# A change to a kernel

A Trainium2 kernel in raw Bass. Each change is traced through the code before it is run; then its result is given, and at the end why.

## The inputs

From the reference program:

~~~python
D_MODEL = 1024
BATCH = 1
SEQ = 1024
DEPTH = 1
D_MIX = D_MODEL
NSA_HEADS = 8
NSA_KV_HEADS = 2
NSA_HEAD_DIM = 64
NSA_WIDTH = NSA_HEADS * NSA_HEAD_DIM
NSA_KV_WIDTH = NSA_KV_HEADS * NSA_HEAD_DIM
CMP_LEN = 32
CMP_STRIDE = 16
CMP_HIDDEN = 2 * NSA_HEAD_DIM
SLC_BLOCK = 64
SLC_TOPN = 16
WINDOW = 512
Q_BLOCK = 128
HG_HEADS = 4
HG_KEY_DIM = 128
HG_VAL_DIM = 128
HG_WIDTH = HG_HEADS * HG_VAL_DIM
HG_CHUNK = 64
ROPE_THETA = 500000.0
ROT_DIM = NSA_HEAD_DIM // 4
D_FF = 4 * D_MODEL
EPS = 1e-6
NEG = -1e30
IN_SPLITS = (NSA_WIDTH, NSA_KV_WIDTH, NSA_KV_WIDTH, NSA_KV_WIDTH, NSA_KV_WIDTH,
             NSA_KV_WIDTH, NSA_KV_WIDTH, NSA_HEADS * 3,
             HG_HEADS * HG_KEY_DIM, HG_HEADS * HG_KEY_DIM, HG_WIDTH, HG_WIDTH)
D_IN = sum(IN_SPLITS)
kernel_name = 'hymba_nsa_hgrn2_block'
_drawn_inputs = setup_inputs
def setup_inputs(seed: int = 0) -> dict:
    key = jax.random.key(seed)
    ks = jax.random.split(key, 18)
    f32 = jnp.float32
    def w(k, shape, fan_in):
        return jax.random.normal(k, shape, f32) * fan_in ** -0.5
    def gain(k, shape):
        return 1.0 + 0.02 * jax.random.normal(k, shape, f32)
    L = DEPTH
    return {
        'x': jax.random.normal(ks[0], (BATCH, SEQ, D_MODEL), f32),
        'attn_norm': gain(ks[1], (L, D_MODEL)),
        'w_in': w(ks[2], (L, D_MODEL, D_IN), D_MODEL),
        'q_norm': gain(ks[3], (L, NSA_HEAD_DIM)),
        'k_norm': gain(ks[4], (L, NSA_HEAD_DIM)),
        'cmp_pe_k': 0.02 * jax.random.normal(ks[5], (L, CMP_LEN, NSA_HEAD_DIM), f32),
        'cmp_w1_k': w(ks[6], (L, CMP_LEN * NSA_HEAD_DIM, CMP_HIDDEN), CMP_LEN * NSA_HEAD_DIM),
        'cmp_w2_k': w(ks[7], (L, CMP_HIDDEN, NSA_HEAD_DIM), CMP_HIDDEN),
        'cmp_pe_v': 0.02 * jax.random.normal(ks[8], (L, CMP_LEN, NSA_HEAD_DIM), f32),
        'cmp_w1_v': w(ks[9], (L, CMP_LEN * NSA_HEAD_DIM, CMP_HIDDEN), CMP_LEN * NSA_HEAD_DIM),
        'cmp_w2_v': w(ks[10], (L, CMP_HIDDEN, NSA_HEAD_DIM), CMP_HIDDEN),
        'nsa_out_norm': gain(ks[11], (L, NSA_WIDTH)),
        'hgrn_lb': 0.5 * jax.random.normal(ks[12], (L + 1, HG_HEADS * HG_KEY_DIM), f32),
        'hgrn_out_norm': gain(ks[13], (L, HG_VAL_DIM)),
        'w_out': w(ks[14], (L, D_MIX, D_MODEL), D_MIX),
        'mlp_norm': gain(ks[15], (L, D_MODEL)),
        'w_mlp_in': w(ks[16], (L, D_MODEL, D_FF), D_MODEL),
        'w_mlp_out': w(ks[17], (L, D_FF, D_MODEL), D_FF),
    }
def setup_inputs(seed=0):
    import zlib
    import numpy as np
    out = dict(_drawn_inputs(seed))
    spreads = {}
    factors = {'attn_norm': 3.052,
     'q_norm': 7.249,
     'k_norm': 8.0,
     'cmp_pe_k': 47.903,
     'nsa_out_norm': 36.96,
     'hgrn_out_norm': 7.829,
     'mlp_norm': 11.148,
     'cmp_pe_v': 8.0}
    for name, (base, spread) in spreads.items():
        noise = np.random.default_rng([zlib.crc32(name.encode()), seed]).standard_normal(out[name].shape)
        drawn = base * np.exp(spread * noise) if base else spread * noise
        out[name] = __import__('jax').numpy.asarray(drawn.astype(out[name].dtype))
    for name, factor in factors.items():
        out[name] = (out[name] * factor).astype(out[name].dtype)
    return out
~~~

## The kernel

This version passes the check below. Parts that the changes do not touch are left out, as marked.

~~~python
import numpy as np
import concourse.bass as bass
from concourse import mybir
F32 = mybir.dt.float32
F32R = mybir.dt.float32r
BF16 = mybir.dt.bfloat16
I32 = mybir.dt.int32
ALU = mybir.AluOpType
ACT = mybir.ActivationFunctionType
AX = mybir.AxisListType.X
P = 128
S = 1024
D = 1024
NT = S // P
KC = D // P
NH, NG, DK = 8, 2, 64
HPG = NH // NG
CMP_LEN, CMP_STRIDE = 32, 16
NCMP = (S - CMP_LEN) // CMP_STRIDE + 1
NCP = NCMP + 1
CMP_STEPS = CMP_LEN // 2
WIN_T = 512 // P
HH = 4
FF = 4096
BW = 512
EPS = 1e-6
NEG = -1e30
Q0, KC0, VC0, KS0, VS0, KW0, VW0, GT0 = 0, 512, 640, 768, 896, 1024, 1152, 1280
NSAW = 1304
HQ0, HI0 = NSAW, NSAW + 1024
NHEADCOL = KW0 // DK + NG
TAIL = NSAW - 2 * BW
LEVELS = [64, 32, 16, 8, 4, 2, 1]
NF = FF // BW
def as_bf16(a):
    return np.ascontiguousarray((a.view(np.uint32) >> 16).astype(np.uint16))
# ... lines 37 to 60 left out
    def __init__(self, sem):
        self.sem, self.base, self.n = sem, 0, 0
    def mark(self, ins):
        self.n += 1
        return ins.then_inc(self.sem, 1)
    def now(self):
        return self.base + self.n
    def wait(self, eng):
        eng.wait_ge(self.sem, self.now())
    def enter(self, trip, per):
        self.start, self.per = self.base + self.n, per
        self.base, self.n = trip * per + self.start, 0
    def leave(self, trips):
        assert self.n == self.per, (self.n, self.per)
        self.base, self.n = self.start + trips * self.per, 0
class Items:
# ... lines 77 to 116 left out
    def place(self):
        last = [-1] * S_BANKS
        self.banks, self.before = [], []
        for j, (kind, _, _, tiles) in enumerate(self.items):
            choices = [[b] for b in range(S_BANKS)] if len(tiles) <= 4 else [[b, b + 1] for b in range(S_BANKS - 1)]
            mine = min(choices, key=lambda c: (any(self.output_near(last[b], j) for b in c), max(last[b] for b in c)))
            self.banks.append(mine)
            self.before.append([last[b] for b in mine if last[b] >= 0])
            for b in mine:
                last[b] = j
    def output_near(self, u, j):
        near = u >= 0 and self.items[u][0] == "cmp" and j < u + AHEAD + 3
        return near
    def pair(self, j):
        hh, k = divmod(j, self.per_head)
        return NT * hh + (k - 1) // 2
    def pair_end(self, n):
        return (NT + 1) * (n // NT) + 2 + n % NT
    def _prep(self, hh):
        self.prep[hh] = [len(self.groups), len(self.groups) + 1]
        for half in range(2):
            self.groups.append(dict(item=None, hh=hh, half=half, n=4))
PREP_AT = 9
PT_SLOTS = 10
P_SLOTS = 4
AHEAD = 3
S_BANKS = 4
T_BANK = 4
O_BANK = 6
D_SLOTS, E_SLOTS, X_SLOTS = 4, 3, 4
A_BANKS = (0, 1, 5, 6)
def program(nc, x, attn_norm, w_in, q_norm, k_norm, cmp_pe_k, cmp_w1_k, cmp_w2_k, cmp_pe_v, cmp_w1_v,
# ... lines 149 to 152 left out
    def sb(name, shape, dt, offset=None):
        if offset is None:
            n = 2 if dt == BF16 else 4
            for k in shape[1:]:
                n *= k
            n = (n + 31) // 32 * 32
            offset = at["small"]
            at["small"] += n
        return nc.alloc_sbuf_tensor_at(name, list(shape), dt, offset=base + offset)
    HT_H = sb("hT_high", [P, KC, S], F32R, 0)
    HT_L = sb("hT_low", [P, KC, S], F32R, 32768)
    RING = 4
# ... lines 165 to 167 left out
    NSA_AT, FM_AT, HV_AT = 90112, 131840, 164608
# ... lines 169 to 181 left out
    KS_H = sb("k_high", [P, 2, NG, S], F32R, 0)
    KS_L = sb("k_low", [P, 2, NG, S], F32R, 16384)
    QT = sb("q_stack", [P, 2, S], F32R, 32768)
# ... lines 185 to 193 left out
    hK0 = sb("hgrn_k0", [P, BW], F32, 22528)
    hX = sb("hgrn_kq", [P, X_SLOTS, BW], F32, 24576)
    hD = sb("hgrn_diff", [P, D_SLOTS, BW], F32, 32768)
    tree = sb("tree_masks", [P, len(LEVELS) + 1, P], I32, 40960)
    hA = sb("hgrn_A", [P, BW], F32, 45056)
    hQe = sb("hgrn_qe", [P, BW], F32, 47104)
    hKd = sb("hgrn_kend", [P, BW], F32, 49152)
    hKT = sb("hgrn_kendT", [P, BW], F32, 51200)
    hst = sb("hgrn_state", [P, BW], F32, 53248)
    hDe = sb("hgrn_dend", [P, BW], F32, 55296)
    hEe = sb("hgrn_eend", [P, 2, BW], F32, 57344)
    hone = sb("hgrn_reset", [P, 2 * BW], F32, 61440)
    x1 = sb("x1", [P, NT, D], F32, FM_AT)
    row2 = sb("mixed_rows", [P, 2, D], F32, 197376)
    h1_H = sb("hidden_high", [P, 4, S], F32R, NSA_AT)
    h1_L = sb("hidden_low", [P, 4, S], F32R, NSA_AT + 16384)
    relu = sb("relu", [P, 4, BW], F32, HV_AT)
    relu2 = sb("relu_squared", [P, 4, BW], F32, HV_AT + 8192)
    junk2 = sb("squares2", [P, 2, D], F32, HV_AT + 16384)
    gain2 = sb("mlp_gain", [P, D], F32, HV_AT + 24576)
    rope = sb("rope", [P, NT, 16], F32)
    eye = sb("eye", [P, P], F32)
    qg = sb("q_gain", [P, DK], F32)
    kg = sb("k_gain", [P, DK], F32)
    gates = sb("gates", [P, NT, 24], F32)
    valid = sb("valid", [P, NT], F32)
    ssq, rs_a, rs_t, rstd = (sb(n, [P, 64], F32) for n in ("sums_of_squares", "rsqrt_a", "rsqrt_t", "rstd"))
    eps = sb("eps", [P, 1], F32)
    pe_sb = sb("pe_rows", [CMP_STEPS, 2, P], F32, 197376)
    lb_rows = sb("lb_rows", [2 * HH, P], F32, 197376 + 1024)
    negmax = sb("negmax", [P, 34], F32, 63488)
    rsums = sb("row_sums", [P, 2, NT, 2], F32, 63648)
    coef = sb("coef", [P, 2, NT, 2], F32, 63776)
    cmx = sb("cmp_max", [P, 3, NT], F32, 63904)
    cbias = sb("cmp_bias", [P, 2], F32)
    lb = sb("lb", [P, 6, HH], F32)
    w2 = sb("cmp_w2", [P, 2, 2, DK], F32)
    kc_H = sb("cmp_k_high", [P, NG, NCP], F32R)
    kc_L = sb("cmp_k_low", [P, NG, NCP], F32R)
    vc = sb("cmp_v", [P, 2, NG, DK], F32)
    assert base + at["small"] <= nc.sbuf_usable_end, (base, at["small"], nc.sbuf_usable_end)
    ps = nc.alloc_psum_tensor("ps", [P, 8, BW], F32)
    ps_bf = None
    def sem(name):
        return nc.alloc_semaphore(name)
    x_loaded = [sem(f"x_loaded{t}") for t in range(NT)]
    c_loaded = sem("constants_loaded")
    pool_set = sem("pool_set")
    w_loaded = [sem(f"w_loaded{i}") for i in range(RING)]
    w_highs = sem("w_highs")
    w_split = sem("w_split")
    w_used = sem("w_used")
    sums_ready = sem("sums_ready")
    logs_ready = sem("logs_ready")
    root_ready = sem("root_ready")
    norm_step = sem("norm_step")
    rows_ready = sem("rows_ready")
    rowsT_done = sem("rowsT_done")
    rows_high = sem("rows_high")
    rows_low = sem("rows_low")
# ... lines 254 to 313 left out
    mix_step = sem("mix_step")
    res_out = sem("residual_out")
    wo_full = sem("w_out_full")
    sum2_ready = sem("sum2_ready")
    m1_full = sem("hidden_full")
    m1_out = sem("hidden_out")
# ... lines 320 to 325 left out
    NCONST = 12
    def stand_alone(eng):
        eng.sem_inc(waits_passed[eng is nc.vector])
    chunk_no = {"sp": 0, "pool": 0, "pe": 0}
    def load_chunk(eng, n, j, src, width=BW, first=False):
        if not first:
            eng.wait_ge(w_split, n + j - RING + 1)
        eng.dma_start(w_raw[:, j % RING, 0:width], src).then_inc(w_loaded[j % RING], 16)
    def split_chunk(eng, n, n4, j, width=BW, first=False):
        s = j % RING
        eng.wait_ge(w_loaded[s], (n4 + j // RING + 1) * 16)
        if not first:
            eng.wait_ge(w_used, n + j - RING + 1)
        stand_alone(eng)
        eng.tensor_copy(w_high[:, s, 0:width], w_raw[:, s, 0:width]).then_inc(w_highs, 1)
        eng.wait_ge(w_highs, n + j + 1)
        eng.tensor_tensor(w_low[:, s, 0:width], w_raw[:, s, 0:width],
                          w_high[:, s, 0:width].bitcast(F32), ALU.subtract).then_inc(w_split, 1)
    def three_passes(out_ap, a_hl, b_hl, first, last):
        ins = None
        for n, (i, j) in enumerate(((0, 0), (0, 1), (1, 0))):
            ins = nc.tensor.matmul(out_ap, a_hl[i], b_hl[j], start=first and n == 0, stop=last and n == 2)
        return ins
    def chunk_signals(ins, b, k, full):
        if b == 7:
            ins.then_inc(w_used, 1)
        elif k == KC - 1:
            ins.then_inc(full, 1)
    def rows_chunk(pe, n, j, width, full, bank_free=None):
        s, k = j % RING, j % KC
        pe.wait_ge(w_split, n + j + 1)
        for t in range(NT):
            if k == 0 and bank_free is not None:
                bank_free(t)
            a = [h[:, k, t * P:(t + 1) * P] for h in (HT_H, HT_L)]
            b = [w[:, s, 0:width] for w in (w_high, w_low)]
            chunk_signals(three_passes(ps[:, t, 0:width], a, b, k == 0, k == KC - 1), t, k, full)
    def cols_chunk(pe, n, j, full, bank_free=None):
        s, k = j % RING, j % KC
        pe.wait_ge(w_split, n + j + 1)
        for b in range(8):
            c, half = divmod(b, 2)
            if k == 0 and bank_free is not None:
                bank_free(b)
            a = [w[:, s, c * P:(c + 1) * P] for w in (w_high, w_low)]
            r = [h[:, k, half * BW:(half + 1) * BW] for h in (HT_H, HT_L)]
            chunk_signals(three_passes(ps[:, b, :], a, r, k == 0, k == KC - 1), b, k, full)
    def transpose_rows(pe, r, t, src):
        pe.wait_ge(rows_ready, NT * r + t + 1)
        for j in range(2):
            n = 2 * t + j
            if n >= 4:
                pe.wait_ge(rows_low, 16 * r + n - 3)
            for q in range(4):
                c = 4 * j + q
                ins = nc.tensor.transpose(ps[:, n % 4, q * P:(q + 1) * P], src[:, t % 2, c * P:(c + 1) * P], eye[:])
            ins.then_inc(rowsT_done, 1)
    def hT_slice(h, j, t):
        return h[:, 4 * j:4 * j + 4, t * P:(t + 1) * P]
    def bank4(b):
        return ps[:, b, :].rearrange("p (q c) -> p q c", q=4)
    def high_half(act, r, n, j, t):
        act.wait_ge(rowsT_done, 16 * r + n + 1)
        nc.scalar.activation(hT_slice(HT_H, j, t), bank4(n % 4), ACT.Copy).then_inc(rows_high, 1)
    def low_half(dve, r, n, j, t):
        dve.wait_ge(rows_high, 16 * r + n + 1)
        nc.vector.tensor_tensor(hT_slice(HT_L, j, t), bank4(n % 4), hT_slice(HT_H, j, t).bitcast(F32),
                                ALU.subtract).then_inc(rows_low, 1)
    def high_rows(act, r, t):
        for j in range(2):
            high_half(act, r, 2 * t + j, j, t)
    def low_rows(dve, r, t):
        for j in range(2):
            low_half(dve, r, 2 * t + j, j, t)
# ... lines 400 to 402 left out
    head_bufs = [b[:, :, 0:NHEADCOL] for b in (hsum, hrs_a, hrs_t, hrstd)]
    def cols_of(a, b):
        return [x[:, a:b] for x in norm_bufs]
    def root_act(act, bufs, width):
        sums, _, log, root = bufs
        n = roots["act"] = roots["act"] + 1
        act.activation(log, sums, ACT.Ln, bias=eps[:, 0:1], scale=1.0 / width).then_inc(logs_ready, 1)
        act.wait_ge(logs_ready, n)
        act.activation(root, log, ACT.Exp, scale=-0.5).then_inc(root_ready, 1)
    def root_dve(dve, bufs, width):
        n = roots["dve"] = roots["dve"] + 1
        dve.wait_ge(root_ready, n)
        sums, a, t, r = bufs
        vnorm.mark(dve.tensor_scalar(a, sums, 1.0 / width, EPS, ALU.mult, ALU.add))
        vnorm.mark(dve.tensor_tensor(t, r, r, ALU.mult))
        vnorm.wait(dve)
        vnorm.mark(dve.tensor_tensor(t, t, a, ALU.mult))
        vnorm.wait(dve)
        vnorm.mark(dve.tensor_scalar(t, t, -0.5, 1.5, ALU.mult, ALU.add))
        vnorm.wait(dve)
        vnorm.mark(dve.tensor_tensor(r, r, t, ALU.mult))
        vnorm.wait(dve)
    hid2 = nsa[:, 0, KC0:KC0 + 2 * P]
    hid_e = nsa[:, 1, KC0:KC0 + P].rearrange("p (g n) -> p g n", g=NG)[:, :, 0:NCMP]
    CW = NCMP + 2
    hid_all = [ps[:, 5 + kv, 0:NG * CW].rearrange("p (g n) -> p g n", g=NG) for kv in range(2)]
    hid_ps = [h[:, :, 0:NCMP] for h in hid_all]
    def pair_tokens(eng_copy, kv, b):
        for g in range(NG):
            for a in range(2):
                eng_copy(pairs[a * DK:(a + 1) * DK, kv, g, b * BW // 2:(b + 1) * BW // 2],
                         ps[g * DK:(g + 1) * DK, 1 + 2 * kv + b, a:BW:2]).then_inc(tok_pairs[b], 1)
    it = Items()
    def key_stack(tensor, m):
        return tensor[:, m // 4, (m // 2) % 2, (m % 2) * BW:(m % 2 + 1) * BW]
    def stack_half(pe, m, slot, half):
        for q in range(4):
            ins = nc.tensor.transpose(ps[:, T_BANK + m % 2, q * P:(q + 1) * P],
                                      stage[:, slot, 4 * half + q, :, :].rearrange("p a d -> p (a d)"), eye[:])
        ins.then_inc(t_full, 1)
    def scores_view(j):
        w = len(it.items[j][3]) * P
        b = it.banks[j]
        return ps[:, b[0], 0:w] if w <= BW else ps[:, b[0]:b[0] + 2, 0:w // 2]
    def pt_free(eng, m, ib):
        n = it.groups[m]["ptn"] - PT_SLOTS
        if n >= 0:
            old = [u for u in it.groups if u.get("ptn") == n][0]
            eng.wait_ge(pv_done, ib + (old["item"] + 1))
    def tree_halves(ap, b):
        v = ap.rearrange("p (n c) -> p n c", c=2 * b)
        return v[:, :, 0:b], v[:, :, b:2 * b]
    def per_head(ap):
        return ap.rearrange("p (h t) -> p h t", h=HH)
# ... lines 457 to 461 left out
    W_OUT_AT = 8 * len(blocks)
    MLP_AT = W_OUT_AT + 16
    with nc.Block() as block:
        @block.sync
        def _(sp):
# ... lines 467 to 486 left out
            for blk in range(2):
                for k in range(KC):
                    if blk == 0 and k == RING:
                        sp.wait_ge(st_ready, NT + 1)
                        for t in range(NT):
                            sp.dma_start(x1[:, t, :], x[0, t * P:(t + 1) * P, :]).then_inc(x2_loaded, 16)
                    load_chunk(sp, W_OUT_AT, blk * KC + k, w_out[0, k * P:(k + 1) * P, blk * BW:(blk + 1) * BW])
            sp.wait_ge(rows_ready, 2 * NT)
            sp.dma_start(gain2[:], mlp_norm[0].partition_broadcast(P)).then_inc(g2_loaded, 16)
            with sp.Fori(0, NF) as i:
                for j in range(KC):
# ... lines 498 to 502 left out
            for t in range(NT):
                sp.wait_ge(res_out, 16 * (NF + 1) - NT + t + 1)
                sp.dma_start(out[0, t * P:(t + 1) * P, :], x1[:, t, :]).then_inc(out_sent, 16)
            sp.wait_ge(out_sent, 16 * NT)
        @block.gpsimd
        def _(pool):
# ... lines 509 to 517 left out
            def stage_head(n, slot, src):
                pool.tensor_copy(stage[:, slot, :, :, :], src.unsqueeze(2).to_broadcast([P, NT, 2, DK])).then_inc(stage_ready, 1)
# ... lines 520 to 537 left out
            for n in range(4):
                f2 = fm[:, 1, 2 * n:2 * n + 2, :, :].rearrange("p c h t -> p (c h t)")
                pool.tensor_scalar(hk[:, 2 * n:2 * n + 2, :].rearrange("p c x -> p (c x)"), f2, -1.0, 1.0,
                                   ALU.mult, ALU.add).then_inc(k_done, 1)
            pool.wait_ge(bc_done, 4)
            with pool.Fori(0, NT) as c:
# ... lines 544 to 565 left out
        def _(act):
# ... lines 567 to 576 left out
            for g in range(2):
                for t in range(4 * g, 4 * g + 4):
                    act.wait_ge(x_loaded[t], 16)
                    act.activation(junk[:, t % 2, :], x_in[:, t, :], ACT.Square, accum_out=ssq[:, t:t + 1])\
                        .then_inc(sums_ready, 1)
                    act.wait_ge(sums_ready, t + 1)
                root_act(act, cols_of(4 * g, 4 * g + 4), D)
                if g:
# ... lines 585 to 588 left out
            def evacuate(b, blk, dst, func=ACT.Copy):
                if b < 7:
                    act.wait_ge(proj_full, blk * 7 + b + 1)
                else:
                    act.wait_ge(w_used, (blk + 1) * KC)
                act.activation(dst, ps[:, b, 0:dst.shape[-1]] if len(dst.shape) == 2 else
                               ps[:, b, :].rearrange("p (c t) -> p c t", t=P), func).then_inc(proj_out, 1)
# ... lines 596 to 600 left out
            for t in range(NT):
                if t >= 2:
                    act.wait_ge(sq_summed, t - 1)
                else:
                    act.wait_ge(proj_out, 24)
                act.activation(sq[:, t % 2, :], nsa[:, t, 0:NHEADCOL * DK], ACT.Square).then_inc(sq_ready, 1)
            act.activation(gates[:, :, :], nsa[:, :, GT0:NSAW], ACT.Sigmoid).then_inc(gates_done, 1)
            act.wait_ge(sq_summed, NT)
# ... lines 609 to 642 left out
            def att_act(g, pr):
                i = g * 2 + pr
                tb, ab, ib = i * len(it.groups) + 8, i * it.n_act + 8, i * len(it.items)
                def prep(hh):
                    for half, m in enumerate(it.prep[hh]):
                        act.wait_ge(t_full, tb + (m + 1))
                        act.activation(QT[:, hh, half * BW:(half + 1) * BW], ps[:, T_BANK + m % 2, :], ACT.Copy).then_inc(t_act, 1)
                def exponentials(j):
                    kind, hh, t, tiles = it.items[j]
                    act.wait_ge(max_done, ib + (j + 1))
                    act.wait_ge(t_full, tb + (it.of[j - P_SLOTS][-1] + 1 if j >= P_SLOTS else 0))
                    if kind == "cmp":
                        act.activation(probs[:, j % P_SLOTS, 0:BW], cdiff[:], ACT.Exp).then_inc(exp_done, 1)
# ... lines 656 to 663 left out
                    act.activation(o, sv, ACT.Exp, bias=negmax[:, j:j + 1],
                                   accum_out=rsums[:, hh, t, int(kind == "win"):int(kind == "win") + 1]).then_inc(exp_done, 1)
                prep(0)
                exponentials(0)
# ... lines 668 to 686 left out
            for t in range(NT):
                if t >= 2:
                    act.wait_ge(ysum_ready, t - 1)
                act.activation(junk_mix[t % 2], nsa[:, t, 0:BW], ACT.Square, accum_out=ssq[:, t:t + 1]).then_inc(ysum_ready, 1)
            act.wait_ge(ysum_ready, NT)
            root_act(act, cols_of(0, NT), BW)
            with act.Fori(0, NT) as c:
                bc = fm[:, 1, bass.ds(c, 1), :, :].rearrange("p a h t -> p (a h t)")
                for n, b in enumerate(LEVELS):
                    act.wait_ge(d_ready, c * 7 + (n + 1))
                    if n >= E_SLOTS:
                        act.wait_ge(x_ready, c * 14 + 2 * (n - E_SLOTS + 1))
                    (d1, d2), (e1, e2) = tree_halves(hD[:, n % D_SLOTS, :], b), tree_halves(hE[:, n % E_SLOTS, :], b)
                    act.activation(e2, d2, ACT.Exp).then_inc(e_half, 1)
                    act.activation(e1, d1, ACT.Exp, scale=-1.0).then_inc(e_ready, 1)
                act.wait_ge(st_ready, c + 1)
                act.activation(hK0[:], hk[:, bass.ds(c, 1), :].rearrange("p a x -> p (a x)"), ACT.Copy).then_inc(k0_ready, 1)
                act.wait_ge(de_ready, c + 1)
                act.activation(hEe[:, 1, :], hDe[:], ACT.Exp).then_inc(ee_ready, 1)
                act.activation(hEe[:, 0, :], bc, ACT.Exp).then_inc(eb_ready, 1)
                act.wait_ge(KT_full, c + 1)
                act.activation(hKT[:], ps[:, 3, :], ACT.Copy).then_inc(KT_ready, 1)
                act.wait_ge(st_full, c + 1)
                act.activation(hv[:, 0, bass.ds(c, 1), :].rearrange("p a x -> p (a x)"), ps[:, 2, :], ACT.Copy)\
                    .then_inc(ho_out, 1)
            act.wait_ge(st_ready, NT + 1)
            act.wait_ge(ho_out, NT)
            for g in range(2):
                for t in range(4 * g, 4 * g + 4):
                    for h in range(HH):
                        n = NT + HH * t + h
                        if n >= NT + 2:
                            act.wait_ge(ysum_ready, n - 1)
                        act.activation(junk_mix[n % 2][:, 0:P], hv[:, 0, t, h * P:(h + 1) * P], ACT.Square,
                                       accum_out=ssq[:, n:n + 1]).then_inc(ysum_ready, 1)
                act.wait_ge(ysum_ready, NT + 4 * HH * (g + 1))
                root_act(act, cols_of(NT + 4 * HH * g, NT + 4 * HH * (g + 1)), P)
                for n in range(4 * g, 4 * g + (4 if g == 0 else 12)):
                    high_half(act, 1, n, *divmod(n, NT))
            for g in range(2):
                for t in range(4 * g, 4 * g + 4):
                    act.wait_ge(res_out, NT + t + 1)
                    if t >= 2:
                        act.wait_ge(sum2_ready, t - 1)
                    act.activation(junk2[:, t % 2, :], x1[:, t, :], ACT.Square, accum_out=ssq[:, 48 + t:49 + t]).then_inc(sum2_ready, 1)
                act.wait_ge(sum2_ready, 4 * (g + 1))
                root_act(act, cols_of(48 + 4 * g, 52 + 4 * g), D)
            for t in range(NT):
                high_rows(act, 2, t)
            with act.Fori(0, NF) as i:
                def high(b):
                    act.wait_ge(sqd, i * 8 + (b + 1))
                    c, half = divmod(b, 2)
                    act.activation(h1_H[:, c, half * BW:(half + 1) * BW], relu2[:, b % 4, :], ACT.Copy).then_inc(h_high, 1)
                for b in range(8):
                    if b < 7:
                        act.wait_ge(m1_full, i * 7 + (b + 1))
                    else:
                        act.wait_ge(w_used, i * 16 + (MLP_AT + KC))
                    act.activation(relu[:, b % 4, :], ps[:, b, :], ACT.Relu).then_inc(m1_out, 1)
                    if b:
                        high(b - 1)
                high(7)
        @block.vector
        def _(dve):
            dve.wait_ge(c_loaded, 16 * NCONST)
            def rows(t):
                if t >= 2:
                    dve.wait_ge(rowsT_done, 2 * (t - 1))
                dve.scalar_tensor_tensor(row[:, t % 2, :], x_in[:, t, :], rstd[:, t:t + 1], gain_row[:],
                                         ALU.mult, ALU.mult).then_inc(rows_ready, 1)
            for g in range(2):
                root_dve(dve, cols_of(4 * g, 4 * g + 4), D)
                for t in range(4 * g, 4 * g + 4):
                    rows(t)
                    if t:
                        low_rows(dve, 0, t - 1)
            low_rows(dve, 0, NT - 1)
            for t in range(NT):
                dve.wait_ge(sq_ready, t + 1)
                dve.tensor_reduce(hsum[:, t, 0:NHEADCOL],
                                  sq[:, t % 2, :].rearrange("p (h d) -> p h d", d=DK), AX, ALU.add).then_inc(sq_summed, 1)
            st = Steps(prep_step)
            st.mark(dve.tensor_scalar(qg[:], qg[:], DK ** -0.5, None, ALU.mult))
# ... lines 771 to 774 left out
            with dve.Fori(0, NT) as t:
# ... lines 776 to 788 left out
                for part in range(2):
                    if part == 0:
                        ra, rb = qv[:, :, 0:8], qv[:, :, 8:16]
                        co, si = (rope[:, bass.ds(t, 1), 8 * i:8 * i + 8].to_broadcast([P, NH, 8]) for i in range(2))
                        tm = [rtmp[:, i, 0:64].rearrange("p (h e) -> p h e", e=8) for i in range(4)]
                    else:
                        ra, rb = kv[:, :, :, 0:8], kv[:, :, :, 8:16]
                        co, si = (rope[:, bass.ds(t, 1), 8 * i:8 * i + 8].unsqueeze(1).to_broadcast([P, 3, NG, 8]) for i in range(2))
# ... lines 797 to 800 left out
                    st.mark(dve.tensor_tensor(ra, tm[0], tm[1], ALU.subtract))
                    st.mark(dve.tensor_tensor(rb, tm[2], tm[3], ALU.add))
                st.wait(dve)
            st.leave(NT)
# ... lines 805 to 811 left out
            dve.wait_ge(lb_exp, 1)
            hs.mark(dve.tensor_tensor(lb[:, 4, :], lb[:, 2, :], lb[:, 3, :], ALU.add))
            hs.wait(dve)
            hs.mark(dve.reciprocal(lb[:, 4, :], lb[:, 4, :]))
            hs.wait(dve)
            hs.mark(dve.tensor_tensor(lb[:, 0, :], lb[:, 2, :], lb[:, 4, :], ALU.mult))
            hs.wait(dve)
            hs.mark(dve.tensor_scalar(lb[:, 1, :], lb[:, 0, :], -1.0, 1.0, ALU.mult, ALU.add))
            for kv in range(2):
                dve.wait_ge(tokT_done, 2 * kv + 2)
                pair_tokens(dve.tensor_copy, kv, 1)
            hs.mark(dve.memset(hid2, 0.0))
            for kv in range(2):
# ... lines 825 to 828 left out
                for a in range(2):
                    ins = dve.scalar_tensor_tensor(hid2.rearrange("p (g a n) -> p g a n", g=NG, a=2)[:, :, a, 0:NCMP],
                                                   hid_ps[kv], cbias[:, kv:kv + 1], hid_e, ALU.add, ALU.mult)
                    ins.then_inc(hid_ready, 1) if a else hs.mark(ins)
                if kv == 0:
                    dve.wait_ge(cmp_high, 1)
# ... lines 835 to 844 left out
            def att_dve(g, pr):
                i = g * 2 + pr
                tb, ab, vb, ib = i * len(it.groups) + 8, i * it.n_act + 8, i * it.n_dve + 8, i * len(it.items)
                def prep(hh):
                    for half, m in enumerate(it.prep[hh]):
                        dve.wait_ge(t_act, ab + it.groups[m]["act_after"])
                        q = QT[DK:P, hh, half * BW:(half + 1) * BW]
                        dve.tensor_tensor(q, ps[DK:P, T_BANK + m % 2, :], q.bitcast(F32), ALU.subtract).then_inc(t_dve, 1)
# ... lines 853 to 865 left out
                def finalize(j):
# ... lines 867 to 891 left out
                    o_bank = O_BANK + it.pair(j) % 2
                    at_.mark(dve.scalar_tensor_tensor(y, ps[:, o_bank, 0:DK], coef[:, hh, t, 0:1], y, ALU.mult, ALU.add))
                    at_.wait(dve)
                    dve.scalar_tensor_tensor(y, ps[:, o_bank, DK:2 * DK], coef[:, hh, t, 1:2], y, ALU.mult, ALU.add)\
                        .then_inc(o_free, 1)
                prep(0)
                maximum(0)
                maximum(1)
                for j in range(len(it.items)):
# ... lines 901 to 905 left out
                    if kind == "cmp":
                        dve.wait_ge(exp_done, ib + (j + 1))
                        dve.tensor_reduce(cmx[:, 1, :], probs[:, j % P_SLOTS, 0:BW].rearrange("p (t n) -> p t n", n=NCP),
                                          AX, ALU.add).then_inc(csum_done, 1)
                    for m in it.of[j]:
                        if it.groups[m]["dve"]:
# ... lines 912 to 929 left out
            for n in range(4):
                f2 = fm[:, 1, 2 * n:2 * n + 2, :, :].rearrange("p c h t -> p (c h t)")
                dve.wait_ge(ln_done, n + 1)
                dve.wait_ge(k_done, n + 1)
                dve.tensor_tensor_scan(f2, hone[:], hlf[:, n, :], 0.0, ALU.mult, ALU.add).then_inc(bc_done, 1)
            dve.wait_ge(bc_done, 4)
            dve.wait_ge(t_loaded, 16)
            root_dve(dve, cols_of(0, NT), BW)
            dve.wait_ge(g_loaded, 32)
            sst, mx = Steps(st_step), Steps(mix_step)
            with dve.Fori(0, NT) as c:
# ... lines 941 to 944 left out
                def merge(u):
                    dve.wait_ge(A_full, c * 8 + (u + 1))
                    if u:
                        dve.wait_ge(A_merged, c * 8 + u)
                    stand_alone(dve)
                    dve.copy_predicated(per_head(hA[:]), tree[:, u, :].unsqueeze(1).to_broadcast([P, HH, P]),
                                        per_head(ps[:, A_BANKS[u % len(A_BANKS)], :])).then_inc(A_merged, 1)
                for n, b in enumerate(LEVELS):
                    dve.wait_ge(e_half, c * 7 + (n + 1))
                    if n >= X_SLOTS:
                        dve.wait_ge(A_full, c * 8 + (n - X_SLOTS + 1))
                    x_, e_ = tree_halves(hX[:, n % X_SLOTS, :], b), tree_halves(hE[:, n % E_SLOTS, :], b)
                    dve.tensor_tensor(x_[1], tree_halves(q_c, b)[1], e_[1], ALU.mult).then_inc(x_ready, 1)
                    dve.wait_ge(e_ready, c * 7 + (n + 1))
                    dve.tensor_tensor(x_[0], tree_halves(k_c, b)[0], e_[0], ALU.mult).then_inc(x_ready, 1)
                    if n >= 2:
                        merge(n - 2)
                dve.wait_ge(eb_ready, c + 1)
                dve.tensor_tensor(hQe[:], q_c, hEe[:, 0, :], ALU.mult).then_inc(qe_ready, 1)
                for u in range(5, 8):
                    merge(u)
                gt = hv[:, 1, bass.ds(c, 1), :].rearrange("p a x -> p (a x)")
                mx.mark(dve.tensor_tensor(per_head(gt), per_head(gt), hgain.unsqueeze(1).to_broadcast([P, HH, P]), ALU.mult))
                y = nsa[:, bass.ds(c, 1), 0:BW].rearrange("p a x -> p (a x)")
                mx.mark(dve.scalar_tensor_tensor(y, y, rstd[:, bass.ds(c, 1)], ngain, ALU.mult, ALU.mult))
                dve.wait_ge(st_full, c + 1)
                for h in range(HH):
                    cols = slice(h * P, (h + 1) * P)
                    ins = dve.scalar_tensor_tensor(hst[:, cols], hst[:, cols], hEe[:, 0, (h + 1) * P - 1:(h + 1) * P],
                                                   ps[:, 4, cols], ALU.mult, ALU.add)
                    ins.then_inc(st_ready, 1) if h == HH - 1 else sst.mark(ins)
            sst.leave(NT)
            mx.leave(NT)
            mx.wait(dve)
            for g in range(2):
                root_dve(dve, cols_of(NT + 4 * HH * g, NT + 4 * HH * (g + 1)), P)
                for t in range(4 * g, 4 * g + 4):
                    o = hv[:, 0, t, :]
                    mx.mark(dve.tensor_tensor(per_head(o), per_head(o), rstd[:, NT + HH * t:NT + HH * (t + 1)].unsqueeze(2)
                                              .to_broadcast([P, HH, P]), ALU.mult))
                    low_half(dve, 1, t, 0, t)
                    mx.wait(dve)
                    dve.tensor_tensor(o, o, hv[:, 1, t, :], ALU.mult).then_inc(rows_ready, 1)
            for t in range(NT):
                low_half(dve, 1, NT + t, 1, t)
            def add_banks(full, count, used, half):
                for t in range(NT):
                    if t < 7:
                        dve.wait_ge(full, count + (t + 1))
                    else:
                        dve.wait_ge(w_used, used)
                    xs = x1[:, t, half * BW:(half + 1) * BW]
                    dve.tensor_tensor(xs, ps[:, t, :], xs, ALU.add).then_inc(res_out, 1)
            dve.wait_ge(x2_loaded, 16 * NT)
            for half in range(2):
                add_banks(wo_full, 7 * half, W_OUT_AT + KC * (half + 1), half)
            dve.wait_ge(g2_loaded, 16)
            for g in range(2):
                root_dve(dve, cols_of(48 + 4 * g, 52 + 4 * g), D)
                for t in range(4 * g, 4 * g + 4):
                    if t < 2:
                        dve.wait_ge(rowsT_done, 32)
                    else:
                        dve.wait_ge(rowsT_done, 32 + 2 * (t - 1))
                    dve.scalar_tensor_tensor(row2[:, t % 2, :], x1[:, t, :], rstd[:, 48 + t:49 + t], gain2[:],
                                             ALU.mult, ALU.mult).then_inc(rows_ready, 1)
                    if t:
                        low_rows(dve, 2, t - 1)
            low_rows(dve, 2, NT - 1)
            with dve.Fori(0, NF) as i:
                def low(b):
                    dve.wait_ge(h_high, i * 8 + (b + 1))
                    c, half = divmod(b, 2)
                    cols = slice(half * BW, (half + 1) * BW)
                    dve.tensor_tensor(h1_L[:, c, cols], relu2[:, b % 4, :], h1_H[:, c, cols].bitcast(F32), ALU.subtract)\
                        .then_inc(h_low, 1)
                for b in range(8):
                    dve.wait_ge(m1_out, i * 8 + (b + 1))
                    dve.tensor_tensor(relu2[:, b % 4, :], relu[:, b % 4, :], relu[:, b % 4, :], ALU.mult).then_inc(sqd, 1)
                    if b:
                        low(b - 1)
                low(7)
                for half in range(2):
                    add_banks(m2_full, i * 14 + 7 * half, i * 16 + (MLP_AT + KC + 4 * (half + 1)), half)
        @block.tensor
        def _(pe):
            pe.wait_ge(c_loaded, 16 * NCONST)
            for t in range(NT):
                transpose_rows(pe, 0, t, row)
            def compress_pe(pe):
                pe.wait_ge(proj_out, 40)
                for kv in range(2):
                    nc.tensor.transpose(ps[:, 0, kv * CMP_STEPS:(kv + 1) * CMP_STEPS], pe_sb[:, kv, :],
                                        eye[0:CMP_STEPS, 0:CMP_STEPS])
                nc.tensor.transpose(ps[:, 0, 64:64 + 2 * HH], lb_rows[:], eye[0:2 * HH, 0:2 * HH]).then_inc(smallT, 1)
# ... lines 1040 to 1055 left out
                for kv in range(2):
                    pe.wait_ge(hid_ready, kv + 1)
                    h2 = hid2.rearrange("p (g a n) -> p g a n", g=NG, a=2)
                    if kv == 0:
                        nc.tensor.matmul(ps[:, 0, 0:P].rearrange("p (g n) -> p g n", g=NG), w2[:, 0, :, :].rearrange("p a d -> p (a d)"),
                                         h2[:, :, 0, :], start=True, stop=True).then_inc(cmp_full, 1)
                    else:
                        for g in range(NG):
                            ins = nc.tensor.matmul(ps[:, 7, g * DK:(g + 1) * DK], h2[:, g, :, :].rearrange("p a n -> p (a n)"),
# ... lines 1065 to 1071 left out
            def freed(blk):
                return lambda b: pe.wait_ge(proj_out, (blk - 1) * 8 + (b + 1))
            for pair in range(3):
                if pair == 2:
                    compress_pe(pe)
                with pe.Fori(0, 2) as i:
                    blk = i + (1 + 2 * pair)
                    for j in range(KC):
                        if pair == 1:
                            cols_chunk(pe, blk * KC, j, proj_full, freed(blk))
                        else:
                            rows_chunk(pe, blk * KC, j, BW, proj_full, freed(blk))
            pe.wait_ge(proj_out, 8 * len(blocks))
            for m in range(8):
                n, half = divmod(m, 2)
                if half == 0:
                    pe.wait_ge(stage_ready, n + 1)
# ... lines 1089 to 1095 left out
                def bank_free(m):
                    if m < 2:
                        pe.wait_ge(t_act, ab)
                        pe.wait_ge(t_dve, vb)
                        return
                    u = it.groups[m - 2]
                    if u["act"]:
                        pe.wait_ge(t_act, ab + u["act_after"])
                    if u["dve"]:
                        pe.wait_ge(t_dve, vb + u["dve_after"])
                def prep(hh):
                    pe.wait_ge(stage_ready, i * 2 + (4 + hh + 1))
                    for half, m in enumerate(it.prep[hh]):
                        bank_free(m)
                        stack_half(pe, m, hh, half)
# ... lines 1111 to 1149 left out
                def transposes(j):
                    pe.wait_ge(exp_done, ib + (j + 1))
                    for m in it.of[j]:
                        bank_free(m)
                        u = it.groups[m]
                        for q in range(u["n"]):
                            ins = nc.tensor.transpose(ps[:, T_BANK + m % 2, q * P:(q + 1) * P],
                                                      probs[:, j % P_SLOTS, (u["first"] + q) * P:(u["first"] + q + 1) * P], eye[:])
                        ins.then_inc(t_full, 1)
# ... lines 1159 to 1199 left out
                def product(u, lhs, rhs):
                    for h in range(HH):
                        ins = nc.tensor.matmul(ps[:, A_BANKS[u % len(A_BANKS)], h * P:(h + 1) * P], lhs(h), rhs(h),
                                               start=True, stop=True)
                    ins.then_inc(A_full, 1)
# ... lines 1205 to 1233 left out
            for n in range(2 * NT):
                j, t = divmod(n, NT)
                if j:
                    pe.wait_ge(rows_ready, NT + t + 1)
                if n >= 4:
                    pe.wait_ge(rows_low, 16 + n - 3)
                for q in range(4):
                    src = hv[:, 0, t, q * P:(q + 1) * P] if j else nsa[:, t, q * P:(q + 1) * P]
                    ins = nc.tensor.transpose(ps[:, n % 4, q * P:(q + 1) * P], src, eye[:])
                ins.then_inc(rowsT_done, 1)
            pe.wait_ge(rows_low, 32)
            for j in range(16):
                rows_chunk(pe, W_OUT_AT, j, BW, wo_full,
                           (lambda b: pe.wait_ge(res_out, b + 1)) if j >= KC else None)
            pe.wait_ge(res_out, 16)
            for t in range(NT):
                transpose_rows(pe, 2, t, row2)
            pe.wait_ge(rows_low, 48)
            with pe.Fori(0, NF) as i:
                n = i * 16 + MLP_AT
                for j in range(KC):
                    cols_chunk(pe, n, j, m1_full, lambda b: pe.wait_ge(res_out, i * 16 + (8 + b + 1)))
                for j in range(KC):
                    half, fc = divmod(j, 4)
# ... lines 1258 to 1261 left out
                    for t in range(NT):
                        if fc == 0:
                            if half == 0:
                                pe.wait_ge(m1_out, i * 8 + (t + 1))
                            else:
                                pe.wait_ge(res_out, i * 16 + (16 + t + 1))
                        a = [h[:, fc, t * P:(t + 1) * P] for h in (h1_H, h1_L)]
                        r = [w[:, s_, :] for w in (w_high, w_low)]
# ... lines 1270 to 1274 left out
_INS = ["x", "attn_norm", "w_in", "q_norm", "k_norm", "cmp_pe_k", "cmp_w1_k", "cmp_w2_k", "cmp_pe_v", "cmp_w1_v",
        "cmp_w2_v", "nsa_out_norm", "hgrn_lb", "hgrn_out_norm", "w_out", "mlp_norm", "w_mlp_in", "w_mlp_out"]
def kernel(**inputs):
# ... lines 1278 to 1285 left out
    for name, a in data.items():
        arrays[f"in_{name}_dram"] = a
        args.append(nc.dram_tensor(f"in_{name}_dram", a.shape, _mybir.dt.from_np(a.dtype), kind="ExternalInput").ap())
    out = nc.dram_tensor("out_0_dram", (1, S, D), _mybir.dt.float32, kind="ExternalOutput").ap()
# ... lines 1290 to 1293 left out
~~~

## The check

Each version is built for the chip and then run in the instruction-level simulator with its race detector on. The run must end, and the outputs must be finite and agree with the reference within bounds. A version can fail by a data race, a semaphore race, a deadlock, NaN or inf, wrong values, a read of memory that it has not written, or a refusal by the build. The simulator fills memory that was never written with NaN and refuses most reads of bytes that still belong to an earlier tile. The race detector takes semaphore waits and drains, with what follows from them, as order. Queue order serves between TensorE's matmuls and transposes, except in the row-tile case below; on another engine it does not order a compute instruction's write after an earlier compute instruction's read, whatever the distance. It also counts as data races, when nothing orders them, two engines on one PSUM bank and 32-partition quadrant, reads included; two matmuls from different row tiles of one tiling mode into one bank and quadrant; and two Pool instructions in which different Q7 cores both read or both write the same 16 partitions, the cores being counted from each operand's start partition. A wait on an engine's compute instruction covers its earlier compute instructions. Most reads of SBUF or PSUM bytes last written under another tensor's name are refused, padding included.

## Change 1, to the kernel above

~~~diff
--- before.py
+++ after.py
@@ -218,6 +218,7 @@
     gates = sb("gates", [P, NT, 24], F32)
     valid = sb("valid", [P, NT], F32)
     ssq, rs_a, rs_t, rstd = (sb(n, [P, 64], F32) for n in ("sums_of_squares", "rsqrt_a", "rsqrt_t", "rstd"))
+    ssq2 = sb("sums_of_halves", [P, 2, NT], F32)
     eps = sb("eps", [P, 1], F32)
     pe_sb = sb("pe_rows", [CMP_STEPS, 2, P], F32, 197376)
     lb_rows = sb("lb_rows", [2 * HH, P], F32, 197376 + 1024)
@@ -712,6 +713,8 @@
             act.wait_ge(st_ready, NT + 1)
             act.wait_ge(ho_out, NT)
             for g in range(2):
+                for n in range(4 * g, 4 * g + 4):
+                    high_half(act, 1, n, 0, n)
                 for t in range(4 * g, 4 * g + 4):
                     for h in range(HH):
                         n = NT + HH * t + h
@@ -721,16 +724,20 @@
                                        accum_out=ssq[:, n:n + 1]).then_inc(ysum_ready, 1)
                 act.wait_ge(ysum_ready, NT + 4 * HH * (g + 1))
                 root_act(act, cols_of(NT + 4 * HH * g, NT + 4 * HH * (g + 1)), P)
-                for n in range(4 * g, 4 * g + (4 if g == 0 else 12)):
-                    high_half(act, 1, n, *divmod(n, NT))
-            for g in range(2):
-                for t in range(4 * g, 4 * g + 4):
-                    act.wait_ge(res_out, NT + t + 1)
-                    if t >= 2:
-                        act.wait_ge(sum2_ready, t - 1)
-                    act.activation(junk2[:, t % 2, :], x1[:, t, :], ACT.Square, accum_out=ssq[:, 48 + t:49 + t]).then_inc(sum2_ready, 1)
-                act.wait_ge(sum2_ready, 4 * (g + 1))
-                root_act(act, cols_of(48 + 4 * g, 52 + 4 * g), D)
+            for t in range(NT):
+                high_half(act, 1, NT + t, 1, t)
+            for half in range(2):
+                for t in range(NT):
+                    n = NT * half + t
+                    act.wait_ge(res_out, n + 1)
+                    if n >= 2:
+                        act.wait_ge(sum2_ready, n - 1)
+                    act.activation(junk2[:, t % 2, 0:BW], x1[:, t, half * BW:(half + 1) * BW], ACT.Square,
+                                   accum_out=ssq2[:, half, t:t + 1]).then_inc(sum2_ready, 1)
+                    if half and t % 4 == 3:
+                        g = t // 4
+                        act.wait_ge(sums_ready, NT + g + 1)
+                        root_act(act, cols_of(48 + 4 * g, 52 + 4 * g), D)
             for t in range(NT):
                 high_rows(act, 2, t)
             with act.Fori(0, NF) as i:
@@ -977,12 +984,13 @@
             mx.leave(NT)
             mx.wait(dve)
             for g in range(2):
+                for t in range(4 * g, 4 * g + 4):
+                    low_half(dve, 1, t, 0, t)
                 root_dve(dve, cols_of(NT + 4 * HH * g, NT + 4 * HH * (g + 1)), P)
                 for t in range(4 * g, 4 * g + 4):
                     o = hv[:, 0, t, :]
                     mx.mark(dve.tensor_tensor(per_head(o), per_head(o), rstd[:, NT + HH * t:NT + HH * (t + 1)].unsqueeze(2)
                                               .to_broadcast([P, HH, P]), ALU.mult))
-                    low_half(dve, 1, t, 0, t)
                     mx.wait(dve)
                     dve.tensor_tensor(o, o, hv[:, 1, t, :], ALU.mult).then_inc(rows_ready, 1)
             for t in range(NT):
@@ -1000,16 +1008,19 @@
                 add_banks(wo_full, 7 * half, W_OUT_AT + KC * (half + 1), half)
             dve.wait_ge(g2_loaded, 16)
             for g in range(2):
+                dve.wait_ge(sum2_ready, NT + 4 * (g + 1))
+                four = slice(4 * g, 4 * g + 4)
+                dve.tensor_tensor(ssq[:, 48 + 4 * g:52 + 4 * g], ssq2[:, 0, four], ssq2[:, 1, four], ALU.add).then_inc(sums_ready, 1)
                 root_dve(dve, cols_of(48 + 4 * g, 52 + 4 * g), D)
-                for t in range(4 * g, 4 * g + 4):
-                    if t < 2:
-                        dve.wait_ge(rowsT_done, 32)
-                    else:
-                        dve.wait_ge(rowsT_done, 32 + 2 * (t - 1))
-                    dve.scalar_tensor_tensor(row2[:, t % 2, :], x1[:, t, :], rstd[:, 48 + t:49 + t], gain2[:],
-                                             ALU.mult, ALU.mult).then_inc(rows_ready, 1)
-                    if t:
-                        low_rows(dve, 2, t - 1)
+            for t in range(NT):
+                if t < 2:
+                    dve.wait_ge(rowsT_done, 32)
+                else:
+                    dve.wait_ge(rowsT_done, 32 + 2 * (t - 1))
+                dve.scalar_tensor_tensor(row2[:, t % 2, :], x1[:, t, :], rstd[:, 48 + t:49 + t], gain2[:],
+                                         ALU.mult, ALU.mult).then_inc(rows_ready, 1)
+                if t:
+                    low_rows(dve, 2, t - 1)
             low_rows(dve, 2, NT - 1)
             with dve.Fori(0, NF) as i:
                 def low(b):
~~~

### Trace

1. Hunks in order.
 - `ssq2`, [P, 2, 8] F32, 64 bytes in the small area.
 - ACT mix phase: `high_half(act, 1, n, 0, n)` for four n moves ahead of each group's squares; n = 8..15 follow both groups.
 - ACT residual sums: sixteen half-row squares into `ssq2` and `junk2[..., 0:BW]`, with waits on `res_out` and `sum2_ready`; `root_act` follows a new wait on `sums_ready`.
 - DVE mix phase: four `low_half` calls move ahead of `root_dve`.
 - DVE MLP norm: waits `sum2_ready`, adds the halves into `ssq[:, 48:56]`, increments `sums_ready`, runs both roots; then one loop of eight `row2` rows.

2. Counts of the moved halves. ACT order is n = 0..3, then 4..7, then 8..15, so `rows_high` still goes 17..32 in order of n. DVE order is 0..3, 4..7, 8..15, so `rows_low` does the same. The values in `high_half` (`16 * r + n + 1`) and `low_half` still name the right instruction.

3. Can the new order deadlock? PE transposes n = 0..3 need none of these halves through a printed wait; what precedes them is left out.
 - ACT high 0..3 waits `rowsT_done` 17..20. DVE low 0..3 waits `rows_high` 17..20. PE n = 4 waits `rows_low` 17, n = 7 waits 20.
 - ACT squares and the first root need no DVE result. ACT then waits `rowsT_done` 21..24.
 - DVE passes its first root, issues `rows_ready` 9..12, then waits `rows_high` 21..24, which ACT gives before its second squares.
 - PE n = 8 waits `rows_ready` 9 and `rows_low` 21; n = 11 waits 12 and 24; n = 12 waits `rows_ready` 13 and `rows_low` 25. Low 8, which gives 25, follows DVE's second group, which needs only ACT's second root. ACT reaches that root before high 8.
 The printed lines form no cycle.

4. PSUM banks. Transpose n uses bank n % 4, and n ≥ 4 waits for low n - 4. Low n waits for high n, and high n for transpose n. Bank 0 therefore goes PE, ACT, DVE, PE with a semaphore at each change.

5. Earlier writes over HGRN buffers. `HT_H` chunks 0..3 cover bytes 0..16384, `HT_L` chunks 0..3 cover 32768..49152, where `hD`, `tree`, `hA` and `hQe` lie. Formerly low 0 followed a root; does something still order it after the last `tree` read by `copy_predicated`? ACT waits `st_ready, NT + 1` and `ho_out, NT` before high 0. The last `st_ready` comes after DVE's merges, and a wait on a compute instruction covers its engine's earlier compute instructions. Low 0 waits on `rows_high` from that ACT instruction, so DVE's own reads are covered. PE reads of `hA` and `hQe` are covered by `rowsT_done`, signalled later on the same PE queue. ACT's `hD` reads precede its `ho_out`. Pool's `hD` writes fed those reads.

6. `junk_mix` against the moved writes. Its address is left out. The old order already wrote high 0..3 before the second group's squares, and low 0..3 could run beside them, so scratch touching those columns would have spoilt the old result. Columns of t = 4..7 are newly written ahead of the second group's squares. The printed lines show no overlap.

7. DVE between root and product. `root_dve` ends with `vnorm.wait(dve)`, so `rstd` is settled for the first `mx.mark`. The product into `o` is still followed by `mx.wait(dve)` before the gate multiply. Taking `low_half` from between removes no wait needed there.

8. ACT half sums. n = 0 waits `res_out` 1, n = 7 waits 8, n = 8 waits 9, n = 15 waits 16. `add_banks` increments in half-major order, so `res_out` n + 1 proves `x1[:, t, half]` is written. While ACT reads columns 0..511 of row t, DVE may write 512..1023: disjoint bytes.
 `junk2` slot is t % 2, which equals n % 2. n = 2 waits `sum2_ready` 1, n = 8 waits 7 (n = 6 done), n = 15 waits 14 (n = 13 done). The rewrite is ordered.
 `junk2` lies at HV_AT + 16384 over `hv[:, 1, 0:4]`, and is now written after `res_out` 1 rather than 9. DVE's last `hv[:, 1]` reads come before its first `add_banks`, so `res_out` 1 covers them.

9. The `sums_ready` handshake. The first phase raised it to 8 from ACT, each value awaited by ACT. DVE waits `sum2_ready` 12 (n = 11, half 1, t = 3), adds, gives 9. ACT, after issuing n = 11, waits 9 and runs the root. DVE waits `root_ready`, then `sum2_ready` 16; ACT has moved on to n = 12..15 with no DVE need beyond `res_out` 16, complete already. Then 10, and the second root. Could another increment meet 9? Printed increments are ACT's eight and DVE's two, all ordered, so no other meets it.

10. Operands. `ssq2[:, half, t:t + 1]` is [P, 1], and its eight-element halves sliced by four match `ssq[:, 48:52]`. All lie in SBUF, F32, starting on partition 0. ACT writes each entry before DVE reads it. DVE writes `ssq` 48..55 under that name; the mix phase ends at column 39. DVE's own read in `root_dve` follows `root_ready`, which chains through ACT's `sums_ready` wait to the add. The sum of two half sums equals the row sum up to rounding.

11. The single `row2` loop. `rstd` 48..55 are ready. t = 2 waits `rowsT_done` 34, both transposes of t = 0. PE t = 2 needs `rows_low` 33, given by `low_rows(dve, 2, 0)`, which DVE runs after row 1. ACT enters `high_rows` after its second root, which DVE has already served. Row 7 waits 44, then low 6 and low 7 close. Later `x1` additions follow ACT's reads through `sum2_ready`. No cycle here.

12. Forecast: the riskiest access is the early `HT_L` write over `tree` and its neighbours, closed by ACT's `st_ready, NT + 1` wait passed on through `rows_high`. The early `junk2` write is closed by `res_out`. What remains is the unseen `junk_mix` address and 64 more bytes in the small area. A pass is expected.

Verdict before the run: it passes the check (chance of passing: 88 in 100).

### Result

The version passed the check.

## Why change 1 passed

A near version deadlocked:

~~~text
DeadlockException: Deadlock detected!
simulate(): machine quiescent with 29 timeline(s) still parked — deadlock:
  core 0 I-1213: parked on SemWait { wait: SyncWait { sync_type: semaphore, id: 116, ant_name: Some("w_used"), wait_mode: sem_ge_reg, wait_value: None, wait_reg: Some("Pool_tmp_1173") }, receive_overhead_ns: 8 }
  core 0 I-2283: parked on SemWait { wait: SyncWait { sync_type: semaphore, id: 117, ant_name: Some("sums_ready"), wait_mode: sem_ge_imm, wait_value: Some(10), wait_reg: None }, receive_overhead_ns: 8 }
[cut]
~~~

From that version to this one:

~~~diff
--- before.py
+++ after.py
@@ -1013,13 +1013,13 @@
                 dve.tensor_tensor(ssq[:, 48 + 4 * g:52 + 4 * g], ssq2[:, 0, four], ssq2[:, 1, four], ALU.add).then_inc(sums_ready, 1)
                 root_dve(dve, cols_of(48 + 4 * g, 52 + 4 * g), D)
-                for t in range(4 * g, 4 * g + 4):
-                    if t < 2:
-                        dve.wait_ge(rowsT_done, 32)
-                    else:
-                        dve.wait_ge(rowsT_done, 32 + 2 * (t - 1))
-                    dve.scalar_tensor_tensor(row2[:, t % 2, :], x1[:, t, :], rstd[:, 48 + t:49 + t], gain2[:],
-                                             ALU.mult, ALU.mult).then_inc(rows_ready, 1)
-                    if t:
-                        low_rows(dve, 2, t - 1)
+            for t in range(NT):
+                if t < 2:
+                    dve.wait_ge(rowsT_done, 32)
+                else:
+                    dve.wait_ge(rowsT_done, 32 + 2 * (t - 1))
+                dve.scalar_tensor_tensor(row2[:, t % 2, :], x1[:, t, :], rstd[:, 48 + t:49 + t], gain2[:],
+                                         ALU.mult, ALU.mult).then_inc(rows_ready, 1)
+                if t:
+                    low_rows(dve, 2, t - 1)
             low_rows(dve, 2, NT - 1)
             with dve.Fori(0, NF) as i:
~~~

The place most easily broken is the crossed handshake between ACT and DVE. ACT runs both MLP-norm roots, each behind `act.wait_ge(sums_ready, NT + g + 1)`, before any `high_rows(act, 2, t)`. So DVE must issue both half-sum additions without needing a round-2 high half first. The passing version does: the `for g` loop holds only the wait on `sum2_ready`, the addition and `root_dve`; the rows follow in `for t in range(NT)`.

In the near version the rows of group 0 stood inside that loop. At t = 1 DVE reached `low_rows(dve, 2, 0)`, which waits `rows_high` 33. That increment comes from `high_rows(act, 2, 0)`, behind ACT's wait for `sums_ready` 10. The value 10 comes from DVE's group-1 addition, behind the same `low_rows`. The message shows I-2283 parked on `sums_ready` with `wait_value: Some(10)`, exactly ACT's g = 1 wait; DVE's parked wait is not in the printed part and is likely `rows_high` 33. The Pool wait on `w_used` is likely a consequence, since PE could not finish the rows.

The rule, from the code: each engine's waits are met in its program order, so two queues must not each hold the other's increment behind their own wait.

On a chip. No chip run of this version is shown, and a pass in the simulator leaves that open.

The trace in hindsight. The forecast was right. Steps 9 and 11 decided it: step 9 follows `sums_ready` 9 and 10 with DVE needing nothing more from ACT than the squares and roots, and step 11 places `high_rows` after the second root, "which DVE has already served". They do not spell out that interleaving rows with the roots would close a cycle. Recounted: `rows_low` 33, `rowsT_done` 34 and 44, `sum2_ready` 12 and 16 agree with the code. Step 6 rested on the left-out `junk_mix` address, and step 3 partly on left-out PE lines; the result settles both for the simulator, along with the small-area growth.

To carry over. When a change makes one engine's later stage wait for a new increment from another engine, check that the other engine issues that increment before any wait on work the first engine does after that stage.
